# A change to a kernel

A Trainium2 kernel in Tile. Each change is traced through the code before it is run; then its result is given, and at the end why.

## The inputs

From the reference program:

~~~python
D_MODEL = 1024
BATCH = 1
SEQ = 512
DEPTH = 2
HEAD_DIM = 128
N_MEM_TOK = 256
MEM_HEADS = 4
MEM_W = MEM_HEADS * HEAD_DIM
A_GROUPS = ((128, 1), (512, 4), (2048, 16))
N_A_GROUPS = len(A_GROUPS)
A_HEADS = 8
A_W = A_HEADS * HEAD_DIM
B_Q_HEADS = 8
B_KV_HEADS = 2
B_GROUP = B_Q_HEADS // B_KV_HEADS
B_W = B_Q_HEADS * HEAD_DIM
B_KV_W = B_KV_HEADS * HEAD_DIM
MIX_W = A_W
BRANCH_W = MIX_W + MEM_W
IN_A = 3 * N_A_GROUPS * A_W + MEM_W + BRANCH_W
IN_B = B_W + 2 * B_KV_W + MEM_W + BRANCH_W
ROPE_THETA = 500000.0
ROT_DIM_A = HEAD_DIM // 4
AXIAL_THETA = 10000.0
GRID_W = 64
Q_BLOCK = 128
EPS = 1e-6
N_A = (DEPTH + 1) // 2
N_B = DEPTH // 2
kernel_name = 'hybrid_dilated_axial_gqa_encoder'
_drawn_inputs = setup_inputs
def setup_inputs(seed: int = 0) -> dict:
    key = jax.random.key(seed)
    ks = jax.random.split(key, 16)
    nrm = jax.random.normal
    f32 = jnp.float32
    return {
        'x': nrm(ks[0], (BATCH, SEQ, D_MODEL), f32),
        'mem': nrm(ks[1], (BATCH, N_MEM_TOK, D_MODEL), f32),
        'norm_g': 1.0 + 0.01 * nrm(ks[2], (DEPTH, D_MODEL), f32),
        'mem_norm_g': 1.0 + 0.01 * nrm(ks[3], (DEPTH, D_MODEL), f32),
        'w_mem_kv': nrm(ks[4], (DEPTH, D_MODEL, 2 * MEM_W), f32) * D_MODEL ** -0.5,
        'mem_qn_g': 1.0 + 0.01 * nrm(ks[5], (DEPTH, HEAD_DIM), f32),
        'mem_kn_g': 1.0 + 0.01 * nrm(ks[6], (DEPTH, HEAD_DIM), f32),
        'w_out': nrm(ks[7], (DEPTH, BRANCH_W, D_MODEL), f32) * BRANCH_W ** -0.5,
        'w_in_a': nrm(ks[8], (N_A, D_MODEL, IN_A), f32) * D_MODEL ** -0.5,
        'qn_a': 1.0 + 0.01 * nrm(ks[9], (N_A, N_A_GROUPS, HEAD_DIM), f32),
        'kn_a': 1.0 + 0.01 * nrm(ks[10], (N_A, N_A_GROUPS, HEAD_DIM), f32),
        'w_in_b': nrm(ks[11], (N_B, D_MODEL, IN_B), f32) * D_MODEL ** -0.5,
        'qn_b': 1.0 + 0.01 * nrm(ks[12], (N_B, HEAD_DIM), f32),
        'kn_b': 1.0 + 0.01 * nrm(ks[13], (N_B, HEAD_DIM), f32),
    }
def setup_inputs(seed=0):
    import zlib
    import numpy as np
    out = dict(_drawn_inputs(seed))
    spreads = {}
    factors = {'norm_g': 8.0,
     'mem_norm_g': 8.0,
     'mem_qn_g': 8.0,
     'mem_kn_g': 8.0,
     'qn_a': 8.0,
     'kn_a': 8.0,
     'qn_b': 8.0,
     'kn_b': 8.0}
    for name, (base, spread) in spreads.items():
        noise = np.random.default_rng([zlib.crc32(name.encode()), seed]).standard_normal(out[name].shape)
        drawn = base * np.exp(spread * noise) if base else spread * noise
        out[name] = __import__('jax').numpy.asarray(drawn.astype(out[name].dtype))
    for name, factor in factors.items():
        out[name] = (out[name] * factor).astype(out[name].dtype)
    return out
~~~

## The kernel

This version passes the check below. Parts that the changes do not touch are left out, as marked.

~~~python
import math
from contextlib import ExitStack
import numpy as np
import concourse.bass as bass
import concourse.tile as tile
from concourse import mybir
from concourse._compat import with_exitstack
F32 = mybir.dt.float32
F32R = mybir.dt.float32r
AF = mybir.ActivationFunctionType
ALU = mybir.AluOpType
AX = mybir.AxisListType
PSUM = bass.MemoryType.PSUM
DRAM = bass.MemoryType.DRAM
D, S, NM = 1024, 512, 256
# ... lines 16 to 28 stand in the diff
        self.urgent = []
        self.bulk = []
        self.after = []
    def spawn(self, gen, delay=0):
        self.urgent.append([self.slot + delay, gen])
    def later(self, gen, delay=0):
        self.bulk.append([self.slot + delay, gen])
    def late(self, f):
        self.after.append(f)
    def _step(self, q, t):
        try:
            t[0] = self.slot + max(1, next(t[1]))
        except StopIteration:
            q.remove(t)
    def tick(self, bulk=None):
        self.slot += 1
        for t in list(self.urgent):
            if t[0] <= self.slot:
                self._step(self.urgent, t)
        n = bulk or BULK
        for t in self.bulk[:ACTIVE]:
# ... lines 50 to 55 stand in the diff
    def drain(self):
        while self.urgent or self.bulk:
            self.tick(ACTIVE)
@with_exitstack
def trunk_kernel(ctx: ExitStack, tc: tile.TileContext, x, mem, wall, norm_g, mem_norm_g, gcol,
                 qn_a, kn_a, qn_b, kn_b, ident_d, mask_d, tab_a, tab_b, out):
    nc = tc.nc
    V, A, G, T = nc.vector, nc.scalar, nc.gpsimd, nc.tensor
    pool = ctx.enter_context(tc.tile_pool(name="pool", bufs=1))
    small = ctx.enter_context(tc.tile_pool(name="small", bufs=6))
    psum = ctx.enter_context(tc.tile_pool(name="psum", bufs=4, space=PSUM))
    dram = ctx.enter_context(tc.tile_pool(name="dram", bufs=4, space=DRAM))
    ctx.enter_context(tc.manual_schedule())
    drv = Driver()
    def big(dt=F32, name="big"):
        return pool.tile([128, 2048], dt, tag="big", name=name, bufs=NBIG)
    def m4(dt=F32, name="m4"):
        return pool.tile([128, 1024], dt, tag="m4", name=name, bufs=NM4)
    def s2(dt=F32, name="s2"):
        return pool.tile([128, 512], dt, tag="s2", name=name, bufs=NS2)
    def pj(name="pj"):
        return psum.tile([128, 512], F32, tag="pj", name=name, bufs=4)
    def at(name="at"):
        return psum.tile([128, 512], F32, tag="at", name=name, bufs=4)
    def sm(n, name):
        return small.tile([128, n], F32, tag="sm%d" % n, name=name)
    def split(hi, lo, src, act=True):
        if act:
            A.copy(hi, src)
        else:
            V.tensor_copy(hi, src)
        V.tensor_tensor(lo, src, hi.bitcast(F32), ALU.subtract)
    def mm3(o, lh, ll, rh, rl, start, stop):
        T.matmul(o, lh, rh, start=start, stop=False, skip_group_check=True)
        T.matmul(o, lh, rl, start=False, stop=False, skip_group_check=True)
# ... lines 91 to 97 stand in the diff
            d = g = 0
            for c, kind in enumerate(PLAN):
                base = len(self.items)
                if kind in GROUPS:
                    units, nb = GROUPS[kind]
                    for u in range(units):
                        for x in (2 * u, 2 * u + 1):
                            self.items.append((c, "P", x))
                            self.last.append(g + (u + 1) * nb - 1)
                            self.allocs.append(((c, "P", x), d, kind))
                            d += 1
# ... lines 109 to 115 stand in the diff
                            self.last.append(g)
                            self.need.append(len(self.items))
                            g += 1
# ... lines 119 to 170 left out
            return key in self.tile and (force or self.g - self.at[key] >= (LEAD if key[1][0] != "T" else 1))
# ... lines 172 to 194 left out
        def hi(self, force=False):
# ... lines 196 to 214 left out
        def ready(self, n):
            while self.n_lo < n:
                if self.n_hi == self.n_lo:
                    key = self.items[self.n_hi]
                    if key not in self.tile:
                        self.dma()
                    if key not in self.tile:
                        assert self.sum(True, key), (self.g, key)
                    assert self.hi(True), (self.g, key)
                self.lo()
# ... lines 225 to 237 left out
    W = Weights()
    def chunk(units, nb, group, evac):
        ps = [None] * nb
        for u in range(units):
            w = []
            for h, l in (W.take(), W.take()):
                w += [(h[:, k * 512:(k + 1) * 512], l[:, k * 512:(k + 1) * 512]) for k in range(2)]
            for b in range(nb):
                if u == 0:
                    ps[b] = pj()
                group(w, u, b, ps[b])
                W.advance()
                if u == units - 1:
# ... lines 251 to 257 stand in the diff
            t = snap[name, u] = s2(name="sn")
            A.copy(t, b)
            yield 1
            if name == "s3":
# ... lines 262 to 264 left out
                yield from ev("22", u, c)
        def add(q, name, u, b):
            t = snap[name, u]
            V.tensor_tensor(t, b, t, ALU.add)
            yield 1
# ... lines 270 to 275 stand in the diff
                wh, wo = [t.rearrange("p (k c) -> p k c", c=n) for t in W.take()]
                ah, al = act[a][:, 0], act[a][:, 1]
# ... lines 278 to 283 stand in the diff
                        kk = x * per + k
                        st, sp = fresh and kk == 0 and (units == 2 or b == 0), kk == 3
                        if tokens:
                            mm3(o, ah[:, kk, bs], al[:, kk, bs], wh[:, k], wo[:, k], st, sp)
# ... lines 288 to 295 left out
                drv.tick()
    def rstd_of(ss, n):
        r = sm(n, "rstd")
        e = sm(n, "mse")
        G.tensor_scalar(e, ss, EPS, None, ALU.add)
# ... lines 301 to 319 stand in the diff
            return self.tiles[part][4 * j // self.per][:, 4 * j % self.per:4 * j % self.per + 4, cs]
    def norm_1(xb, both=False):
        ss = sm(2, "ss")
        for j in range(2):
            jk = s2(name="sq")
# ... lines 325 to 331 left out
    def norm_2(xb, r, row, js=(0, 1)):
        for j in js:
            V.scalar_tensor_tensor(xb[j], xb[j], r, row[j], ALU.mult, ALU.mult)
    def turn4(src, hi, lo, mid=None):
        p = at("xT")
        for k in range(4):
            T.transpose(p[:, k * 128:(k + 1) * 128], src[:, k * 128:(k + 1) * 128], ident)
        if mid:
            mid()
        split(hi, lo, p.rearrange("p (k t) -> p k t", k=4))
    def norm_3(xb, dst, c0, j):
        cs = slice(c0, c0 + 128)
        turn4(xb[j], dst.block(0, j, cs), dst.block(1, j, cs))
    def nat(b):
        return lambda act, p, k: act.part[p][k][:, b * 128:(b + 1) * 128]
    NAT = [nat(b) for b in range(4)]
    def proj_t(act, sels, evac):
        def group(w, u, b, p):
            for k in range(4):
# ... lines 351 to 363 stand in the diff
            jk = small.tile([128, 128], F32, tag="junk", name="junk", bufs=2)
            A.activation(jk, p[:, j * 128:(j + 1) * 128], AF.Square, scale=QS, accum_out=ss[:, j:j + 1])
        return rstd_of(ss, n)
    def head_mul(p, r, n=4, dst=None):
        xn = (s2(name="xn") if dst is None else dst).rearrange("p (a b) -> p a b", a=4)
        V.tensor_tensor(xn[:, 0:n], p.rearrange("p (a b) -> p a b", a=4)[:, 0:n],
                        r[:, 0:n, None].to_broadcast([128, n, 128]), ALU.mult)
        return xn
    def transpose4(xn, n=4):
        p = at("qT")
        for j in range(n):
            T.transpose(p[:, j * 128:(j + 1) * 128], xn[:, j, :], ident)
        return p.rearrange("p (a b) -> p a b", a=4)
    gq_m = [gc[:, 6 + i:7 + i] for i in range(2)]
    gk_m = [gc[:, 8 + i:9 + i] for i in range(2)]
    def halves(t):
        return [t[:, 0:512], t[:, 512:1024]]
    def row_load(name, src, t=None):
        rows[name] = t or [s2(name="row") for _ in range(2)]
# ... lines 383 to 390 left out
    def row_keep(name, r):
        t = halves(m4(name="row"))
        for j in range(2):
            A.copy(t[j], r[j])
        rows[name] = t
    def row_spread(name):
        row_keep(name, row_bank(name))
# ... lines 398 to 404 stand in the diff
        yield 3
        row_spread("m")
        yield 1
        n = [norm_1(t[0])]
        yield 1
        n.append(norm_1(t[1]))
# ... lines 411 to 417 stand in the diff
            yield 1
        Ms[layer] = M
    def put_norm(q, gain, hi, lo):
        drv.late(lambda: A.activation(hi, q, AF.Copy, scale=gain))
        yield 1
        V.scalar_tensor_tensor(lo, q, gain, hi.bitcast(F32), ALU.mult, ALU.subtract)
    def mem_kv(layer, M):
        kt_ = [m4(F32R, "kmT").rearrange("p (h t) -> p h t", h=4) for _ in range(2)]
        vt_ = [m4(F32R, "vm").rearrange("p (b e) -> p b e", b=2) for _ in range(2)]
        def ev_k(b, p):
            r = head_sq(p)
            yield 1
            xn = head_mul(p, r)
            yield 1
            q = transpose4(xn)
            cs = slice(b * 128, (b + 1) * 128)
            yield from put_norm(q, gk_m[layer], kt_[0][:, :, cs], kt_[1][:, :, cs])
        def ev_v(b, p):
            A.copy(vt_[0][:, b], p)
            yield 1
            V.tensor_tensor(vt_[1][:, b], p, vt_[0][:, b].bitcast(F32), ALU.subtract)
# ... lines 439 to 447 stand in the diff
                        drv.late(lambda f=f, i=t - k: f(i))
                    else:
                        f(t - k)
            yield 1
    def mem_attn(qm, km, vm, put):
        sc, pr, pts, tp, oo = {}, {}, {}, {}, {}
        def score(i):
            h, b2 = divmod(i, 2)
            sp = sc[i] = at("sm").rearrange("p (b k) -> p b k", b=2)
            for j in range(2):
                cs = slice((2 * b2 + j) * 128, (2 * b2 + j + 1) * 128)
                mm3(sp[:, j, :], qm[h // 2][0][:, h % 2, cs], qm[h // 2][1][:, h % 2, cs], km[0][:, h, :], km[1][:, h, :], True, True)
        def top(i):
            pr[i] = (sm(2, "nmm"), sm(2, "denm"), s2(name="pm").rearrange("p (b k) -> p b k", b=2))
            V.tensor_reduce(pr[i][0], sc[i], axis=AX.X, op=ALU.max, negate=True)
        def exps(i):
            nm, den, pp = pr[i]
# ... lines 465 to 467 left out
        def scale(i):
            _, den, pp = pr[i]
            rd = sm(2, "rdm")
# ... lines 471 to 473 left out
        def turn(i):
            pp = pr.pop(i)[2]
# ... lines 476 to 481 left out
        def hi(i):
            A.copy(pts[i][0], tp[i])
        def lo(i):
# ... lines 485 to 494 left out
        def out_(i):
            h, b2 = divmod(i, 2)
            if b2:
                os = put(h)
                A.copy(os, oo.pop(h))
# ... lines 500 to 545 stand in the diff
    nc.scalar.dma_start(ident, ident_d)
    row0 = m4(name="row0")[0:1, :]
    nc.sync.dma_start(row0, norm_g[0:1, :])
    rows["x0"] = halves(row0)
    for c, n in enumerate(XW):
        nc.sync.dma_start(xt[c], xv[c])
        W.dma(n)
    tabA = s2(name="tabA")[:, 0:256].rearrange("p (b c d) -> p b c d", b=2, c=4)
    grA = s2(name="grA")[:, 0:192].rearrange("p (s c) -> p s c", s=6)
    nc.sync.dma_start(gc, gcol)
    nc.sync.dma_start(mask, mask_d)
# ... lines 557 to 591 stand in the diff
        V.tensor_scalar(gc[:, 6:8], gc[:, 6:8], QS, None, ALU.mult)
        V.memset(gk[0:32, :], 1.0)
        V.tensor_scalar(grA[:, 0:3], grA[:, 0:3], QS, None, ALU.mult)
        yield 1
        for cs_ in range(2):
            G.tensor_tensor(ropeA[:, cs_], tabA[:, cs_, :, None, :].to_broadcast([128, 4, 6, 32]),
                            grA[:, None].to_broadcast([128, 4, 6, 32]), ALU.mult)
            yield 1
    first = row_bank("x0", WARM)
# ... lines 601 to 618 stand in the diff
    drv.spawn(setup(), SET_AT)
    v0d = dram.tile([S, D], F32, name="v0d", bufs=1)
# ... lines 621 to 626 left out
    s_chunk(512, H, ev_v0, pre=second)
    km, vm = mem_kv(0, Ms[0])
    od = dram.tile([12, 128, S], F32, name="od", bufs=1)
    o_done = set()
# ... lines 631 to 635 left out
    qm = [[m4(F32R, "qm").rearrange("p (h t) -> p h t", h=2) for _ in range(2)] for _ in range(2)]
    seen = [0]
    def ev_qm(q, u, t):
# ... lines 639 to 641 left out
        head_mul(t, r, dst=t)
# ... lines 643 to 647 left out
        hi, lo = [v[:, :, i * 256:(i + 1) * 256] for v in qm[j]]
# ... lines 649 to 654 left out
        yield from mem_attn(qm, km, vm, lambda h, t=None: put_od(8 + h, t))
    drv.later(mem_a())
    def head_chunk(h):
# ... lines 658 to 661 left out
        n_done = [0]
# ... lines 663 to 671 left out
            ta = small.tile([128, 4, 32], F32, tag="ta", name="ta", bufs=2)
# ... lines 673 to 681 left out
            def put():
                if j:
                    A.activation(ks[:, 0, cs], p[:, 0], AF.Copy, scale=gk[:, 1:2])
                    V.tensor_scalar(ks[:, 1, cs], p[:, 1], gk[:, 2:3], None, ALU.mult)
                else:
                    A.copy(qs[:, :, cs], p[:, 1:3])
                    A.copy(qk0[:, 0].rearrange("p (a c) -> p c a", c=4)[:, b], p[:, 0])
                    V.tensor_scalar(qk0[:, 1].rearrange("p (a c) -> p c a", c=4)[:, b], p[:, 3], gk[:, 0:1], None, ALU.mult)
                n_done[0] += 1
# ... lines 691 to 694 left out
    def attn_a(h, qk0, qs, ks, v12, n_done):
# ... lines 696 to 771 left out
        rd = sm(8, "rd")
# ... lines 773 to 778 left out
        def scale(o):
# ... lines 780 to 789 left out
        def pv(o):
            oo = at("oo")
            for b in range(4):
                cs = slice(b * 128, (b + 1) * 128)
# ... lines 794 to 810 left out
        pv(1)
        yield Y[9]
# ... lines 813 to 852 stand in the diff
        if n:
            for j in range(2):
                nc.sync.dma_start(x1d[b][:, j * 512:(j + 1) * 512], x1[j])
# ... lines 856 to 898 stand in the diff
    nc.sync.dma_start(grB[:, 0], qn_b.to_broadcast([128, 128]))
    nc.sync.dma_start(grB[:, 1], kn_b.to_broadcast([128, 128]))
    def setup_b():
# ... lines 902 to 940 stand in the diff
            h, b = divmod(i, 4)
            qh, ql = qs_b[h // 4]
            cs = slice(b * 128, (b + 1) * 128)
            sc[i] = at("sb")
            mm3(sc[i], qh[h % 4 // 2][:, h % 2, cs], ql[h % 4 // 2][:, h % 2, cs], kbT[0][:, h // 4], kbT[1][:, h // 4], True, True)
        def top(i):
            pr[i] = sm(1, "nmb"), sm(1, "denb"), s2(name="pb")
            V.tensor_reduce(pr[i][0], sc[i], axis=AX.X, op=ALU.max, negate=True)
        def exps(i):
            nm, den, pp = pr[i]
            A.activation(pp, sc.pop(i), AF.Exp, bias=nm, accum_out=den)
        def scale(i):
# ... lines 953 to 959 stand in the diff
            if j == 0:
                pts[b2] = [m4(F32R, "pbT").rearrange("p (k q) -> p k q", k=4) for _ in range(2)]
            tp[i] = at("ptb").rearrange("p (k q) -> p k q", k=4)
            for k in range(4):
                T.transpose(tp[i][:, k, :], pp[:, k * 128:(k + 1) * 128], ident)
        def hi(i):
            b2, j = divmod(i, 2)
            A.copy(pts[b2][0][:, :, j * 128:(j + 1) * 128], tp[i])
        def lo(i):
# ... lines 969 to 979 left out
        def out_(i):
            h, b = divmod(i, 4)
            if b == 1:
                rs[h] = put_ob(h)
            if b % 2:
                A.copy(rs[h][:, (b - 1) * 128:(b + 1) * 128], oo.pop(i))
# ... lines 986 to 1020 stand in the diff
    return w.reshape(k // 256, 2, 128, 512).transpose(0, 2, 1, 3).reshape(k // 256, 128, 1024)
def _quarters(w):
    n = w.shape[1] // 2
    return [w[r * 512:(r + 1) * 512, c * n:(c + 1) * n].reshape(n // 256, 1024 // n, 128, n).transpose(0, 2, 1, 3).reshape(-1, 128, 1024)
            for r, c in ((1, 0), (0, 0), (0, 1), (1, 1))]
def _weights(w_in_a, w_in_b, w_mem_kv, w_out):
    wa, wb = w_in_a[0], w_in_b[0]
    out = []
# ... lines 1029 to 1054 stand in the diff
    def inv(dim, theta):
        e = -np.arange(0, dim, 2, dtype=np.float32) / np.float32(dim)
        return (np.float64(theta) ** e.astype(np.float64)).astype(np.float32)
    pos = np.arange(S)
# ... lines 1059 to 1072 left out
    mask = np.where(np.concatenate([ok_l, ok_s], axis=1), 0.0, -1e30).astype(np.float32)
    return np.eye(128, dtype=np.float32), mask, tab_a, tab_b
def _arrays(inputs):
    f = {k: np.asarray(v) for k, v in inputs.items()}
    ident, mask, tab_a, tab_b = _constants()
# ... lines 1078 to 1086 left out
def kernel(**inputs):
# ... lines 1088 to 1091 left out
    for name, a in _arrays(inputs).items():
        a = np.ascontiguousarray(a)
        arrays[f"in_{name}_dram"] = a
        args.append(nc.dram_tensor(f"in_{name}_dram", a.shape, mybir.dt.from_np(a.dtype), kind="ExternalInput").ap())
    args.append(nc.dram_tensor("out_0_dram", (S, D), F32, kind="ExternalOutput").ap())
# ... lines 1097 to 1100 left out
~~~

## The check

Each version is built for the chip and then run in the instruction-level simulator with its race detector on. The run must end, and the outputs must be finite and agree with the reference within bounds. A version can fail by a data race, a semaphore race, a deadlock, NaN or inf, wrong values, a read of memory that it has not written, or a refusal by the build. The simulator fills memory that was never written with NaN and refuses most reads of bytes that still belong to an earlier tile. Tile gives a tile its slot at its first write; tiles of one tag take their slots in the order in which the code first writes them, while other ready work may be reordered; a deadlock over slots is found when the kernel is built.

## Change 1, to the kernel above

~~~diff
--- before.py
+++ after.py
@@ -16,13 +16,15 @@
 EPS = 1e-6
 QS = 128 ** -0.5
 TCKW = {}
-NBIG, NM4, NS2, SCRATCH = 7, 22, 14, 2048
+Y_POOL, Y2 = ("S4", "S3", "22"), 0
+NBIG, NM4, NS2, SCRATCH = 7, 23, 13, 2048
 RING, LEAD = 4, 2
 LO_POOL, XW, BOTH = (), (1, 2, 0, 5), True
-BULK, ACTIVE, MEM_AT, SET_AT, WARM, MEM_B = 2, 2, 2, 15, 1, 6
+BULK, ACTIVE, MEM_AT, SET_AT, WARM, MEM_B, PREP_Y, ACC_AT, PREP_B, HALF, SC_POOL = 2, 2, 2, 15, 1, 12, 1, 4, 1, True, True
 Y = [3, 2, 2, 2, 3, 2, 2, 1, 1, 1]
-PLAN = ["W2"] + ["T2"] * 2 + ["W1", "W2s"] + ["W2"] * 7 + ["W1"] * 3 + ["O2"] * 2 + ["O1"] * 2 + ["T2b"] * 2 + ["T4"] * 7 + ["O2"] * 2 + ["O1"] * 2
-KEEP = {"T2": 6, "T2b": 4, "T4": 3, "O2": 4, "O1": 4, "W1": 8, "W2": 9, "W2s": 8}
+A_ORDER = "01234567mab"
+PLAN = ["W2"] + ["T2"] * 2 + ["W1", "W2s"] + ["W2" if c.isdigit() else "W1" for c in A_ORDER[1:]] + ["W2"] + ["O1"] * 2 + ["T2b"] * 2 + ["W1b"] * 7 + ["W2b"] + ["O1"] * 2
+KEEP = {"T2": 6, "T2b": 4, "O1": 4, "W1": 8, "W2": 9, "W2s": 8, "W1b": 7, "W2b": 8}
 class Driver:
     def __init__(self):
         self.slot = 0
@@ -50,6 +52,13 @@
             if n and t[0] <= self.slot:
                 self._step(self.bulk, t)
                 n -= 1
+        for f in self.after:
+            f()
+        self.after = []
+    def half(self):
+        for t in self.bulk[:1]:
+            if t[0] <= self.slot + 1:
+                self._step(self.bulk, t)
         for f in self.after:
             f()
         self.after = []
@@ -91,7 +100,7 @@
         T.matmul(o, ll, rh, start=False, stop=stop, skip_group_check=True)
     ORDER = ("21", "11", "T1", "T2", "22", "T3", "T4")
     SUMS = {"T1": ("12", "11", None), "T2": ("22", "T1", "T1"), "T3": ("22", "12", "12"), "T4": ("21", "T2", "21")}
-    GROUPS = {"T2": (2, 2), "T2b": (2, 2), "T4": (2, 4), "O2": (2, 4), "O1": (1, 4)}
+    GROUPS = {"T2": (2, 2), "T2b": (2, 2), "O1": (1, 4)}
     class Weights:
         def __init__(self):
             self.items, self.last, self.need, self.allocs, self.sums = [], [], [], [], []
@@ -109,7 +118,7 @@
                         self.need += [base + 2 * u + 2] * nb
                     g += units * nb
                 else:
-                    n = 1 if kind == "W1" else 2
+                    n = 1 if kind in ("W1", "W1b") else 2
                     for i, k in enumerate(ORDER):
                         for x in range(n):
                             self.items.append((c, k, x))
@@ -251,7 +260,7 @@
                     drv.spawn(evac(b, ps[b]), 2)
                 drv.tick()
     PRODUCTS = (("12", 0, True), ("11", 1, True), ("S1", 0, True), ("S2", 1, False), ("S4", 0, False), ("S3", 1, False), ("22", 0, True))
-    def s_chunk(n, act, ev, tokens=True, pre=None):
+    def s_chunk(n, act, ev, tokens=True, pre=None, half=False):
         units, per = n // 256, 1024 // n
         bank, snap = [None, None], {}
         def keep(name, u, b):
@@ -270,6 +279,8 @@
             yield from ev(q, u, t)
         after = ((keep, "z"), (add, "11", "z"), (keep, "s5"), (keep, "s2"), (add, "12", "s2"), (keep, "s3"), (add, "21", "s3"))
         for i, (a, s, fresh) in enumerate(PRODUCTS):
+            while a not in act:
+                drv.tick()
             if fresh:
                 bank[s] = [pj() for _ in range(units)]
             for x in range(units):
@@ -278,6 +289,8 @@
                 for b in range(2):
                     if pre and i == x == 0 and b:
                         pre()
+                    if half and b:
+                        drv.half()
                     o = bank[s][b] if units == 2 else bank[s][0][:, b * 256:(b + 1) * 256]
                     bs = slice(b * 128, (b + 1) * 128)
                     for k in range(per):
@@ -301,19 +314,20 @@
         G.tensor_tensor(r, e, half[:, 0:n], ALU.pow)
         return r
     ident = pool.tile([128, 128], F32, name="ident")
-    mask = pool.tile([128, 512], F32, name="mask")
     gc = pool.tile([128, 10], F32, name="gc")
     gk = pool.tile([128, 3], F32, name="gk")
-    ropeA = pool.tile([128, 2, 4, 6, 32], F32, name="ropeA")
+    tabs = pool.tile([128, 2048], F32, tag="tabs", name="tabs", bufs=1)
+    mask = tabs[:, 0:512]
+    ropeA = tabs[:, 512:2048].rearrange("p (c b s e) -> p c b s e", c=2, b=4, s=6)
     half = pool.tile([128, 8], F32, name="half")
     ones = pool.tile([1, 128], F32, name="ones")
     V.memset(half, -0.5)
     V.memset(ones, 1.0)
     A.activation(small.tile([128, 1], F32, tag="sm1", name="warm"), half[:, 0:1], AF.Exp)
     class Act:
-        def __init__(self, n, small_=False):
-            per = (1024 if small_ else 2048) // n
-            self.tiles = [[(m4 if small_ else big)(F32R, "act").rearrange("p (k t) -> p k t", k=per) for _ in range(8 // per)] for _ in range(2)]
+        def __init__(self, n):
+            per = 1024 // n
+            self.tiles = [[m4(F32R, "act").rearrange("p (k t) -> p k t", k=per) for _ in range(8 // per)] for _ in range(2)]
             self.part = [[t[:, k] for t in ts for k in range(per)] for ts in self.tiles]
             self.per = per
         def block(self, part, j, cs):
@@ -351,13 +365,26 @@
                 kk = 4 * u + k
                 mm3(p, sels[b](act, 0, kk), sels[b](act, 1, kk), w[k][0], w[k][1], kk == 0, kk == 7)
         chunk(2, len(sels), group, evac)
-    def proj_e(act, evac):
-        def group(w, u, b, p):
-            cs = slice(b * 128, (b + 1) * 128)
-            for k in range(4):
-                kk = 4 * u + k
-                mm3(p, w[k][0][:, cs], w[k][1][:, cs], act.part[0][kk], act.part[1][kk], kk == 0, kk == 7)
-        chunk(2, 4, group, evac)
+    def put_h(H, k, c, src, *mid):
+        if k not in H:
+            H[k] = big(F32R, "h" + k).rearrange("p (a k t) -> p a k t", a=2, k=4)
+        cs = slice(c * 128, (c + 1) * 128)
+        turn4(src, H[k][:, 0, :, cs], H[k][:, 1, :, cs], *mid)
+    def sums_h(H, top, low, c, sums):
+        (a11, a12), (a21, a22) = top, low
+        s1, s2_, s4 = s2(name="xs1"), s2(name="xs2"), s2(name="xs4")
+        V.tensor_tensor(s1, a21, a22, ALU.add)
+        yield 1
+        put_h(H, "S1", c, s1)
+        V.tensor_tensor(s2_, s1, a11, ALU.subtract)
+        G.tensor_tensor(a21, a11, a21, ALU.subtract)
+        G.tensor_tensor(s4, a12, s2_, ALU.subtract)
+        sums.append((s2_, s4, a21, a22))
+    def rest_h(H, sums):
+        for i, k in enumerate(("S2", "S4", "S3", "22")):
+            for c in range(2):
+                put_h(H, k, c, sums[c][i])
+            yield 1
     def head_sq(p, n=4):
         ss = sm(n, "hss")
         for j in range(n):
@@ -398,7 +425,7 @@
     Ms = {}
     def mem_norm(layer):
         row_load("m", mem_norm_g[layer:layer + 1, :])
-        t = [m4(name="m") for _ in range(2)] if layer == 0 else big(name="m").rearrange("p (b d) -> b p d", b=2)
+        t = [m4(name="m") for _ in range(2)]
         for b in range(2):
             nc.sync.dma_start(t[b], mem[b * 128:(b + 1) * 128])
         t = [halves(v) for v in t]
@@ -411,7 +438,7 @@
         norm_2(t[0], n[0], rows["m"])
         yield 1
         norm_2(t[1], n[1], rows["m"])
-        M = Act(NM, True) if layer == 0 else Act(NM)
+        M = Act(NM)
         for b in range(2):
             for j in range(2):
                 norm_3(t[b], M, b * 128, j)
@@ -439,9 +466,11 @@
         proj_t(M, NAT[:2], ev_k)
         proj_t(M, NAT[:2], ev_v)
         return kt_, vt_
-    def pipeline(n, *stages):
+    def pipeline(n, *stages, ready=None):
         last = max(k for k, _, _ in stages)
         for t in range(n + last):
+            while ready and t < n and not ready(t):
+                yield 1
             for k, f, late in stages:
                 if 0 <= t - k < n:
                     if late:
@@ -500,46 +529,112 @@
                 put(h, os)
         yield from pipeline(8, (0, score, 0), (4, pv, 0), (3, turn, 0), (2, scale, 0), (1, exps, 0),
                             (0, top, 1), (3, hi, 1), (3, lo, 1), (4, out_, 1))
-    def gate_chunk(os, first, ys, at_):
-        yt = []
-        for _ in range(4):
-            t = m4(F32R, "y")
-            yt.append((t[:, 0:512], t[:, 512:1024]))
-        def ev(b, p):
-            t = s2(name="th")
-            A.activation(t, p, AF.Tanh, scale=0.5)
-            yield 1
-            V.scalar_tensor_tensor(t, t, 1.0, p, ALU.add, ALU.mult)
-            while len(os) < first + 4:
+    def out_rest(ys, acc, done, evac):
+        for n in range(2):
+            def group(w, u, b, p):
+                cs = slice(b * 128, (b + 1) * 128)
+                while any(y is None for y in ys):
+                    drv.tick()
+                for k in range(4):
+                    mm3(p, ys[k][0][:, cs], ys[k][1][:, cs], w[k][0], w[k][1], k == 0, k == 3)
+            def ev(b, p, n=n):
+                V.tensor_tensor(acc[b][n], p, acc[b][n], ALU.add)
                 yield 1
-            V.scalar_tensor_tensor(t, t, 0.5, os[first + b], ALU.mult, ALU.mult)
-            yield 1
-            A.copy(yt[b][0], t)
-            yield 1
-            V.tensor_tensor(yt[b][1], t, yt[b][0].bitcast(F32), ALU.subtract)
-            ys[at_ + b] = yt[b]
-        proj_e(H, ev)
-    def out_proj(ys, src, evac, tiles):
-        acc = []
-        for b in range(4):
-            nc.sync.dma_start(tiles[b], src[b])
-            acc.append(halves(tiles[b]))
-        for first, units in ((0, 2), (8, 1)):
-            for n in range(2):
-                def group(w, u, b, p):
-                    cs = slice(b * 128, (b + 1) * 128)
-                    k0 = first + 4 * u
-                    while any(ys[k0 + k] is None for k in range(4)):
-                        drv.tick()
-                    for k in range(4):
-                        yh, yl = ys[k0 + k]
-                        mm3(p, yh[:, cs], yl[:, cs], w[k][0], w[k][1], u == k == 0, u == units - 1 and k == 3)
-                def ev(b, p, n=n, last=first > 0):
-                    V.tensor_tensor(acc[b][n], p, acc[b][n], ALU.add)
+                while (n, b) not in done:
                     yield 1
-                    if last:
-                        yield from evac(n, b, acc[b])
-                chunk(units, 4, group, ev)
+                yield from evac(n, b, acc[b])
+            chunk(1, 4, group, ev)
+    def gates(od, o_done):
+        ys, yf, y_done, YW = [None] * 4, [None, None], set(), {}
+        def gate(H, first, g, half=False):
+            yt = [[m4(F32R, "y").rearrange("p (h t) -> p h t", h=2) for _ in range(2)] for _ in range(2)] if g == 2 else None
+            if g < 2:
+                yf[g] = [m4(name="yf") for _ in range(2)]
+            def ev(q, u, t):
+                i, j = int(q[0]) - 1, int(q[1]) - 1
+                h0, ts = first + 2 * j, slice(i * 256, (i + 1) * 256)
+                while not {h0, h0 + 1} <= o_done:
+                    yield 1
+                o = s2(name="og")
+                nc.sync.dma_start(o.rearrange("p (h t) -> p h t", h=2), od[h0:h0 + 2, :, ts].rearrange("h p t -> p h t"))
+                th = s2(name="th")
+                A.activation(th, t, AF.Tanh, scale=0.5)
+                yield 1
+                V.scalar_tensor_tensor(t, th, 1.0, t, ALU.add, ALU.mult)
+                yield 1
+                if g < 2:
+                    V.scalar_tensor_tensor(yf[g][j][:, i * 512:(i + 1) * 512], t, 0.5, o, ALU.mult, ALU.mult)
+                    y_done.add((g, i, j))
+                    return
+                V.scalar_tensor_tensor(t, t, 0.5, o, ALU.mult, ALU.mult)
+                yield 1
+                tv = t.rearrange("p (h t) -> p h t", h=2)
+                A.copy(yt[j][0][:, :, ts], tv)
+                yield 1
+                V.tensor_tensor(yt[j][1][:, :, ts], tv, yt[j][0][:, :, ts].bitcast(F32), ALU.subtract)
+                y_done.add((g, i, j))
+                if {(2, 0, j), (2, 1, j)} <= y_done:
+                    for k in range(2):
+                        ys[2 * j + k] = (yt[j][0][:, k], yt[j][1][:, k])
+            s_chunk(256, H, ev, tokens=False, half=half)
+        def prep_y():
+            def wait(*gi):
+                while not {(g, i, j) for g, i in gi for j in range(2)} <= y_done:
+                    yield 1
+            def put(k, src):
+                t = big(F32R, "y" + k)
+                for j in range(2):
+                    js = slice(j * 512, (j + 1) * 512)
+                    lo = t[:, 1024 + j * 512:1024 + (j + 1) * 512]
+                    A.copy(t[:, js], src[j])
+                    (G if k in Y_POOL else V).tensor_tensor(lo, src[j], t[:, js].bitcast(F32), ALU.subtract)
+                YW[k] = t.rearrange("p (a k t) -> p a k t", a=2, k=4)
+            while None in yf:
+                yield 1
+            a11, a21, a12, a22 = [[yf[g][j][:, i * 512:(i + 1) * 512] for j in range(2)] for g in range(2) for i in range(2)]
+            yield from wait((1, 0))
+            put("12", a12)
+            yield 1
+            yield from wait((0, 0))
+            put("11", a11)
+            yield 1
+            yield from wait((0, 1), (1, 1))
+            s1 = [s2(name="ys") for _ in range(2)]
+            s2_ = [s2(name="ys") for _ in range(2)]
+            for j in range(2):
+                V.tensor_tensor(s1[j], a21[j], a22[j], ALU.add)
+            for j in range(2):
+                (V if Y2 == 0 else G).tensor_tensor(s2_[j], s1[j], a11[j], ALU.subtract)
+            yield 1
+            put("S1", s1)
+            yield 1
+            put("S2", s2_)
+            for j in range(2):
+                G.tensor_tensor(a12[j], a12[j], s2_[j], ALU.subtract)
+            for j in range(2):
+                G.tensor_tensor(a21[j], a11[j], a21[j], ALU.subtract)
+            yield 1
+            for k, src in (("S4", a12), ("S3", a21), ("22", a22)):
+                put(k, src)
+                yield 1
+        return gate, prep_y, YW, ys
+    def out_proj(YW, ys, src, evac, tiles, half=False):
+        acc, done = {}, set()
+        def load():
+            for i in range(2):
+                for u, t in enumerate(tiles()):
+                    nc.sync.dma_start(t, src[2 * i + u])
+                    acc[2 * i + u] = halves(t)
+                yield 2
+        def ev(q, u, t):
+            b, n = 2 * (int(q[0]) - 1) + u, int(q[1]) - 1
+            while b not in acc:
+                yield 1
+            V.tensor_tensor(acc[b][n], t, acc[b][n], ALU.add)
+            done.add((n, b))
+        drv.spawn(load(), ACC_AT)
+        s_chunk(512, YW, ev, half=half)
+        out_rest(ys, acc, done, evac)
     xv = x.rearrange("(p c) d -> c p d", c=4)
     xt = [m4(name="x") for _ in range(4)]
     rows = {}
@@ -557,35 +652,17 @@
     nc.sync.dma_start(tabA, tab_a.rearrange("p (b c d) -> p b c d", b=2, c=4))
     nc.sync.dma_start(grA[:, 0:3], qn_a[0:1, :, 0:32].to_broadcast([128, 3, 32]))
     nc.sync.dma_start(grA[:, 3:6], kn_a[0:1, :, 0:32].to_broadcast([128, 3, 32]))
-    H = {}
+    H, H2 = {}, {}
     xb = [halves(t) for t in xt]
     nst = {}
-    def put(k, c, src, *mid):
-        if c == 0:
-            H[k] = big(F32R, "h" + k).rearrange("p (a k t) -> p a k t", a=2, k=4)
-        cs = slice(c * 128, (c + 1) * 128)
-        turn4(src, H[k][:, 0, :, cs], H[k][:, 1, :, cs], *mid)
     def prep():
         norm_2(xb[2], nst[2], first)
         sums = []
-        def add(c):
-            (a11, a12), (a21, a22) = xb[c], xb[c + 2]
-            s1, s2_, s4 = s2(name="xs1"), s2(name="xs2"), s2(name="xs4")
-            V.tensor_tensor(s1, a21, a22, ALU.add)
-            yield 1
-            put("S1", c, s1)
-            V.tensor_tensor(s2_, s1, a11, ALU.subtract)
-            G.tensor_tensor(a21, a11, a21, ALU.subtract)
-            G.tensor_tensor(s4, a12, s2_, ALU.subtract)
-            sums.append((s2_, s4, a21, a22))
-        yield from add(0)
+        yield from sums_h(H, xb[0], xb[2], 0, sums)
         norm_2(xb[3], nst[3], first)
-        yield from add(1)
-        yield 1
-        for i, k in enumerate(("S2", "S4", "S3", "22")):
-            for c in range(2):
-                put(k, c, sums[c][i])
-            yield 1
+        yield from sums_h(H, xb[1], xb[3], 1, sums)
+        yield 1
+        yield from rest_h(H, sums)
     def setup():
         V.tensor_tensor(gk, gc[:, 0:3], gc[:, 3:6], ALU.mult)
         V.tensor_scalar(gk, gk, QS, None, ALU.mult)
@@ -601,18 +678,18 @@
     nst[0] = norm_1(xb[0], True)
     W.hi(True)
     norm_2(xb[0], nst[0], first, (1,))
-    put("12", 0, xb[0][1], W.lo)
+    put_h(H, "12", 0, xb[0][1], W.lo)
     nst[1] = norm_1(xb[1], BOTH)
     norm_2(xb[1], nst[1], first, (1,))
     norm_2(xb[0], nst[0], first, (0,))
     norm_2(xb[1], nst[1], first, (0,))
     def second():
-        put("12", 1, xb[1][1])
+        put_h(H, "12", 1, xb[1][1])
         W.hi(True)
-        put("11", 0, xb[0][0])
+        put_h(H, "11", 0, xb[0][0])
         nst[2] = norm_1(xb[2], BOTH)
         W.lo()
-        put("11", 1, xb[1][0])
+        put_h(H, "11", 1, xb[1][0])
         W.hi(True)
         nst[3] = norm_1(xb[3], BOTH)
     drv.spawn(prep(), 1)
@@ -813,40 +890,17 @@
         pv(0)
         yield 2
         put_od(h, rs)
-    for h in range(8):
-        drv.later(attn_a(h, *head_chunk(h)))
-    ys = [None] * 12
-    def gate_a(first, at_):
-        yt = [[m4(F32R, "y").rearrange("p (h t) -> p h t", h=2) for _ in range(2)] for _ in range(2)]
-        n_done = [0]
-        def ev(q, u, t):
-            i, j = int(q[0]) - 1, int(q[1]) - 1
-            h0, ts = first + 2 * j, slice(i * 256, (i + 1) * 256)
-            while not {h0, h0 + 1} <= o_done:
-                yield 1
-            o = s2(name="og")
-            nc.sync.dma_start(o.rearrange("p (h t) -> p h t", h=2), od[h0:h0 + 2, :, ts].rearrange("h p t -> p h t"))
-            th = s2(name="th")
-            A.activation(th, t, AF.Tanh, scale=0.5)
-            yield 1
-            V.scalar_tensor_tensor(t, th, 1.0, t, ALU.add, ALU.mult)
-            yield 1
-            V.scalar_tensor_tensor(t, t, 0.5, o, ALU.mult, ALU.mult)
-            yield 1
-            tv = t.rearrange("p (h t) -> p h t", h=2)
-            A.copy(yt[j][0][:, :, ts], tv)
-            yield 1
-            V.tensor_tensor(yt[j][1][:, :, ts], tv, yt[j][0][:, :, ts].bitcast(F32), ALU.subtract)
-            n_done[0] += 1
-            if n_done[0] == 4:
-                for k in range(4):
-                    ys[at_ + k] = (yt[k // 2][0][:, k % 2], yt[k // 2][1][:, k % 2])
-        s_chunk(256, H, ev, tokens=False)
-    gate_a(8, 0)
-    gate_a(0, 4)
-    gate_a(4, 8)
+    gate, prep_y, YW, ys = gates(od, o_done)
+    for c in A_ORDER:
+        if c.isdigit():
+            drv.later(attn_a(int(c), *head_chunk(int(c))))
+        else:
+            if c == "b":
+                drv.spawn(prep_y(), PREP_Y)
+            gate(H, *{"m": (8, 0), "a": (0, 1), "b": (4, 2)}[c])
     x1d = dram.tile([4, 128, D], F32, name="x1d", bufs=1)
     row_load("x1", norm_g[1:2, :])
+    x1b, sums_b = {}, []
     def ev_o(n, b, x1):
         if n == b == 0:
             row_spread("x1")
@@ -856,43 +910,19 @@
             r = norm_1(x1)
             yield 1
             norm_2(x1, r, rows["x1"])
-            yield 1
-            for j in range(2):
-                norm_3(x1, H2, b * 128, j)
+            x1b[b] = x1
+            yield 1
+            if b < 2:
+                put_h(H2, "12", b, x1[1])
+                put_h(H2, "11", b, x1[0])
+            else:
+                yield from sums_h(H2, x1b[b - 2], x1, b - 2, sums_b)
+            if b == 3:
+                yield 1
+                yield from rest_h(H2, sums_b)
     drv.spawn(mem_norm(1), MEM_B)
-    H2 = Act(S)
-    out_proj(ys, xv, ev_o, [m4(name="acc") for _ in range(4)])
-    H = H2
-    km, vm = mem_kv(1, Ms[1])
-    qm = [[m4(F32R, "qm").rearrange("p (h t) -> p h t", h=2) for _ in range(2)] for _ in range(2)]
-    def ev_qb(b, p):
-        r = head_sq(p)
-        yield 1
-        xn = head_mul(p, r)
-        yield 1
-        q = transpose4(xn)
-        cs = slice(b * 128, (b + 1) * 128)
-        for j in range(2):
-            drv.late(lambda j=j: A.activation(qm[j][0][:, :, cs], q[:, 2 * j:2 * j + 2], AF.Copy, scale=gq_m[1]))
-        yield 1
-        for j in range(2):
-            V.scalar_tensor_tensor(qm[j][1][:, :, cs], q[:, 2 * j:2 * j + 2], gq_m[1], qm[j][0][:, :, cs].bitcast(F32),
-                                   ALU.mult, ALU.subtract)
-    proj_t(H, NAT, ev_qb)
-    om, ob = [], []
-    pairs = {}
-    def put_pair(name, res):
-        def put(h, t=None):
-            if t is not None:
-                res.append(t)
-            elif h % 2 == 0:
-                pairs[name] = m4(name=name)
-                return pairs[name][:, 0:512]
-            else:
-                return pairs[name][:, 512:1024]
-        return put
-    drv.later(mem_attn(qm, km, vm, put_pair("om", om)), 3)
-    ropeB = [m4(name="ropeB").rearrange("p (c b e) -> p c b e", c=2, b=4) for _ in range(2)]
+    out_proj(YW, ys, xv, ev_o, lambda: [m4(name="acc") for _ in range(2)])
+    ropeB = pool.tile([128, 2048], F32, tag="tabs", name="tabs", bufs=1).rearrange("p (a c b e) -> p a c b e", a=2, c=2, b=4)
     tb_raw = s2(name="tbraw").rearrange("p (c b e) -> p c b e", c=2, b=4)
     nc.sync.dma_start(tb_raw, tab_b.rearrange("p (c b e) -> p c b e", c=2, b=4))
     grB = s2(name="grB")[:, 0:256].rearrange("p (a e) -> p a e", a=2)
@@ -902,39 +932,79 @@
         V.tensor_scalar(grB[:, 0], grB[:, 0], QS, None, ALU.mult)
         for qk in range(2):
             for cs_ in range(2):
-                G.tensor_tensor(ropeB[qk][:, cs_].rearrange("p b (h e) -> p b h e", h=2),
+                G.tensor_tensor(ropeB[:, qk, cs_].rearrange("p b (h e) -> p b h e", h=2),
                                 tb_raw[:, cs_, :, None, :].to_broadcast([128, 4, 2, 64]),
                                 grB[:, qk].rearrange("p (h e) -> p h e", h=2)[:, None].to_broadcast([128, 4, 2, 64]), ALU.mult)
         yield 1
     drv.spawn(setup_b(), 2)
-    def rope_b(xn, n, qk, b):
-        ta = s2(name="ta").rearrange("p (a b) -> p a b", a=4)
-        sb = s2(name="sb").rearrange("p (a b) -> p a b", a=4)
-        V.tensor_tensor(ta[:, 0:n], xn[:, 0:n], ropeB[qk][:, 0, b, None, :].to_broadcast([128, n, 128]), ALU.mult)
-        G.tensor_tensor(sb[:, 0:n], xn[:, 0:n], ropeB[qk][:, 1, b, None, :].to_broadcast([128, n, 128]), ALU.mult)
-        yield 1
-        V.tensor_tensor(xn[:, 0:n, 0:64], ta[:, 0:n, 0:64], sb[:, 0:n, 64:128], ALU.subtract)
-        V.tensor_tensor(xn[:, 0:n, 64:128], ta[:, 0:n, 64:128], sb[:, 0:n, 0:64], ALU.add)
-        yield 1
+    od_b = dram.tile([12, 128, S], F32, name="odb", bufs=1)
+    o_done_b = set()
+    def put_ob(i, t=None):
+        if t is None:
+            return s2(name="o")
+        nc.sync.dma_start(od_b[i], t)
+        o_done_b.add(i)
+    def turn_h(t):
+        p = at("qT")
+        for n in range(4):
+            m = n % 2 * 2 + n // 2
+            T.transpose(p[:, n * 128:(n + 1) * 128], t[:, m * 128:(m + 1) * 128], ident)
+        return p.rearrange("p (h t) -> p h t", h=2)
+    km, vm = mem_kv(1, Ms[1])
+    qm_b = [[m4(F32R, "qm").rearrange("p (h t) -> p h t", h=2) for _ in range(2)] for _ in range(2)]
+    seen_b = [0]
+    def ev_qmb(q, u, t):
+        i, j = int(q[0]) - 1, int(q[1]) - 1
+        r = head_sq(t)
+        yield 1
+        head_mul(t, r, dst=t)
+        yield 1
+        p = turn_h(t)
+        hi, lo = [v[:, :, i * 256:(i + 1) * 256] for v in qm_b[j]]
+        yield from put_norm(p, gq_m[1], hi, lo)
+        seen_b[0] += 1
+    s_chunk(256, H2, ev_qmb)
+    def mem_b():
+        while seen_b[0] < 4:
+            yield 1
+        yield from mem_attn(qm_b, km, vm, lambda h, t=None: put_ob(8 + h, t))
+    drv.later(mem_b())
+    def rope_b(t, qk, i):
+        def v(x):
+            return x.rearrange("p (b h e) -> p b h e", b=2, h=2)
+        ta, sb = s2(name="ta"), s2(name="sb")
+        V.tensor_tensor(v(ta), v(t), ropeB[:, qk, 0, 2 * i:2 * i + 2, None, :].to_broadcast([128, 2, 2, 128]), ALU.mult)
+        G.tensor_tensor(v(sb), v(t), ropeB[:, qk, 1, 2 * i:2 * i + 2, None, :].to_broadcast([128, 2, 2, 128]), ALU.mult)
+        yield 1
+        x, ta, sb = [y.rearrange("p (a e) -> p a e", a=4) for y in (t, ta, sb)]
+        V.tensor_tensor(x[:, :, 0:64], ta[:, :, 0:64], sb[:, :, 64:128], ALU.subtract)
+        V.tensor_tensor(x[:, :, 64:128], ta[:, :, 64:128], sb[:, :, 0:64], ALU.add)
+        yield 1
+    def ev_rot(t, qk, i, hi, lo):
+        r = head_sq(t)
+        yield 1
+        head_mul(t, r, dst=t)
+        yield from rope_b(t, qk, i)
+        p = turn_h(t)
+        drv.late(lambda: A.copy(hi, p))
+        yield 1
+        V.tensor_tensor(lo, p, hi.bitcast(F32), ALU.subtract)
     kbT = [m4(F32R, "kbT").rearrange("p (h t) -> p h t", h=2) for _ in range(2)]
     vb = [m4(F32R, "vb").rearrange("p (b e) -> p b e", b=4) for _ in range(2)]
-    def late_split(hi, lo, src):
-        drv.late(lambda: A.copy(hi, src))
-        yield 1
-        V.tensor_tensor(lo, src, hi.bitcast(F32), ALU.subtract)
-    def ev_kv(b, p):
-        r = head_sq(p, 2)
-        A.copy(vb[0][:, b], p[:, 256:512])
-        yield 1
-        xn = head_mul(p, r, 2)
-        V.tensor_tensor(vb[1][:, b], p[:, 256:512], vb[0][:, b].bitcast(F32), ALU.subtract)
-        yield from rope_b(xn, 2, 1, b)
-        q = transpose4(xn, 2)
-        cs = slice(b * 128, (b + 1) * 128)
-        yield from late_split(kbT[0][:, :, cs], kbT[1][:, :, cs], q[:, 0:2])
-    proj_t(H, NAT, ev_kv)
+    n_rot = [0]
+    def ev_kv(q, u, t):
+        i, j = int(q[0]) - 1, int(q[1]) - 1
+        if j:
+            hi, lo = [v[:, 2 * i:2 * i + 2] for v in vb]
+            tv = t.rearrange("p (b e) -> p b e", b=2)
+            A.copy(hi, tv)
+            yield 1
+            V.tensor_tensor(lo, tv, hi.bitcast(F32), ALU.subtract)
+        else:
+            yield from ev_rot(t, 1, i, *[v[:, :, i * 256:(i + 1) * 256] for v in kbT])
+        n_rot[0] += 1
+    s_chunk(256, H2, ev_kv, half=HALF)
     qs_b = []
-    put_ob = put_pair("ob", ob)
     def attn_b():
         sc, pr, pts, tp, rs, oo = {}, {}, {}, {}, {}, {}
         def score(i):
@@ -953,7 +1023,7 @@
             _, den, pp = pr[i]
             rd = sm(1, "rdb")
             V.reciprocal(rd, den)
-            V.tensor_scalar(pp, pp, rd, None, ALU.mult)
+            (G if SC_POOL else V).tensor_scalar(pp, pp, rd, None, ALU.mult)
         def turn(i):
             b2, j = divmod(i, 2)
             pp = pr.pop(i)[2]
@@ -986,35 +1056,31 @@
             if b == 3:
                 put_ob(h, rs[h])
         yield from pipeline(32, (0, score, 0), (4, pv, 0), (3, turn, 0), (2, scale, 0), (1, exps, 0),
-                            (0, top, 1), (3, hi, 1), (3, lo, 1), (4, out_, 1))
+                            (0, top, 1), (3, hi, 1), (3, lo, 1), (4, out_, 1),
+                            ready=lambda i: n_rot[0] >= 8 + i // 16 * 4)
     for kvh in range(2):
         qh, ql = [[m4(F32R, "qb").rearrange("p (h t) -> p h t", h=2) for _ in range(2)] for _ in range(2)]
-        def ev_q(b, p, qh=qh, ql=ql):
-            r = head_sq(p)
-            yield 1
-            xn = head_mul(p, r)
-            yield from rope_b(xn, 4, 0, b)
-            q = transpose4(xn)
-            cs = slice(b * 128, (b + 1) * 128)
-            for j in range(2):
-                drv.late(lambda j=j: A.copy(qh[j][:, :, cs], q[:, 2 * j:2 * j + 2]))
-            yield 1
-            for j in range(2):
-                V.tensor_tensor(ql[j][:, :, cs], q[:, 2 * j:2 * j + 2], qh[j][:, :, cs].bitcast(F32), ALU.subtract)
-        proj_t(H, NAT, ev_q)
+        def ev_q(q, u, t, qh=qh, ql=ql):
+            i, j = int(q[0]) - 1, int(q[1]) - 1
+            yield from ev_rot(t, 0, i, *[v[j][:, :, i * 256:(i + 1) * 256] for v in (qh, ql)])
+            n_rot[0] += 1
         qs_b.append((qh, ql))
+        s_chunk(256, H2, ev_q, half=HALF)
         if kvh == 0:
-            drv.later(attn_b(), 5)
-    ys = [None] * 12
-    gate_chunk(om, 0, ys, 0)
-    gate_chunk(ob, 0, ys, 4)
-    gate_chunk(ob, 4, ys, 8)
+            drv.later(attn_b())
+    gate, prep_y, YW, ys = gates(od_b, o_done_b)
+    gate(H2, 8, 0, HALF)
+    gate(H2, 0, 1, HALF)
+    drv.spawn(prep_y(), PREP_B)
+    gate(H2, 4, 2, HALF)
     ov = out.rearrange("(p c) d -> c p d", c=4)
     def ev_o2(n, b, o):
         nc.scalar.dma_start(ov[b][:, n * 512:(n + 1) * 512], o[n])
         yield 1
-    acc = [big(name="acc") for _ in range(2)]
-    out_proj(ys, x1d, ev_o2, [acc[b // 2][:, b % 2 * 1024:(b % 2 + 1) * 1024] for b in range(4)])
+    def acc_b():
+        t = big(name="acc")
+        return t[:, 0:1024], t[:, 1024:2048]
+    out_proj(YW, ys, x1d, ev_o2, acc_b, HALF)
     drv.drain()
 def _pieces(w):
     k = w.shape[0]
@@ -1029,26 +1095,25 @@
     def cols(w, *starts, n=512):
         out.append(_pieces(np.concatenate([w[:, s:s + n] for s in starts], axis=1)))
     def w_o(w):
-        for rows in ((slice(1024, 1536), slice(0, 512)), (slice(512, 1024),)):
-            for c in range(2):
-                out.append(_pieces(np.concatenate([w[r, c * 512:(c + 1) * 512] for r in rows], axis=0)))
+        out.extend(_quarters(np.concatenate([w[1024:1536], w[0:512]], axis=0)))
+        cols(w[512:1024], 0)
+        cols(w[512:1024], 512)
     out += _quarters(wa[:, 6144:7168])
     cols(w_mem_kv[0], 0)
     cols(w_mem_kv[0], 512)
     out += _quarters(wa[:, 9216:9728])
-    for h in range(8):
-        out += _quarters(np.concatenate([wa[:, s * 1024 + h * 128:s * 1024 + (h + 1) * 128] for s in (0, 1, 2, 3, 4, 5, 7, 8)], axis=1))
-    for s in (9728 + 1024, 9728, 9728 + 512):
-        out += _quarters(wa[:, s:s + 512])
+    for c in A_ORDER:
+        if c.isdigit():
+            h = int(c) * 128
+            out += _quarters(np.concatenate([wa[:, s * 1024 + h:s * 1024 + h + 128] for s in (0, 1, 2, 3, 4, 5, 7, 8)], axis=1))
+        else:
+            s = 9728 + {"m": 1024, "a": 0, "b": 512}[c]
+            out += _quarters(wa[:, s:s + 512])
     w_o(w_out[0])
     cols(w_mem_kv[1], 0)
     cols(w_mem_kv[1], 512)
-    cols(wb, 1536)
-    cols(wb, 1024)
-    cols(wb, 0)
-    cols(wb, 512)
-    for s in (2048 + 1024, 2048, 2048 + 512):
-        cols(wb, s)
+    for c in (1536, 1024, 0, 512, 2048 + 1024, 2048, 2048 + 512):
+        out += _quarters(wb[:, c:c + 512])
     w_o(w_out[1])
     return np.ascontiguousarray(np.concatenate(out, axis=0))
 def _constants():
~~~

### Trace

1. The hunks, in order.
   - Constants: `NM4` 22→23, `NS2` 14→13, a new `PLAN` driven by `A_ORDER`, and a new `KEEP`.
   - `Driver.half` steps one bulk task and flushes `after`.
   - `GROUPS` loses T4 and O2; W1b is added.
   - `s_chunk` gains `while a not in act` and `half`.
   - `mask` and `ropeA` become views of `tabs`. `Act` uses only m4.
   - `put_h`, `sums_h` and `rest_h` are lifted out of the layer 0 code. `mem_norm` moves to m4.
   - `pipeline` gains `ready`.
   - `gates`, `prep_y` and `out_proj` form a Strassen-like output product over `YW` (tag big).
   - `ev_o` fills `H2` as a dict. `ropeB` becomes the second tile of tag tabs.
   - Layer 1 mem-q, kv, q and gates use `s_chunk`, with outputs through `od_b`. The softmax scale of `attn_b` moves to G.
   - The host weight order changes to match.

2. Space. Old big+m4+s2: 7·8+22·4+14·2 = 172 KiB. New: 56+92+26 = 174 KiB. `tabs` is 8 KiB, which equals mask (2 KiB) plus ropeA (2·4·6·32·4 = 6 KiB). Growth is 2 KiB; the total cannot be formed from the printed lines.

3. Do plan and weight order agree? Layer 0 after W2s has seven W2, three W1, one W2, two O1. The host emits heads 1–7, m, a, b, then `_quarters` of the 1024x1024 concatenation, then two `cols`. `cols` on 512 rows gives 512//256 = 2 pieces, and O1 with one unit takes 2. Layer 1 has T2b twice, W1b seven times (the host loops over seven starts), W2b, O1 twice. The counts agree.

4. Is the output product algebra right? `yf[g][j][:, i*512...]` holds heads 2j,2j+1 of group g for token half i. The list order g, then i gives a11=(0,0), a21=(0,1), a12=(1,0), a22=(1,1). Group 0 is heads 8–11 and matches `w[1024:1536]`; group 1 is heads 0–3 and matches `w[0:512]`. Put: S1=a21+a22, S2=S1−a11, S4=a12−S2, S3=a11−a21. `sums_h` forms the same four. a12 is overwritten only after `put("12", a12)`, and a21 after s1. `ys` carries heads 4–7 against rows 512:1024. This closes.

5. Views. `YW[k]` is a=2, k=4, t=256, and `t[:, js]` puts j's two heads at k=2j,2j+1 with lo at +1024. In layer 1 a token-major t is (b, h, 128). `turn_h` for n=1 takes m=2, that is b=1, h=0, which lands at h=0, t 128:256. For n=2 it takes m=1, h=1, b=0. `vb` gets `2i:2i+2` blocks of 256 columns. `ropeB` 2·2·4·128 = 2048 elements fits tabs. These are right.

6. Can `a in act` be true while column c=1 is unwritten? For H2, "S1" is created at b=2 and completed at b=3. The last `ev` of `out_rest` starts 2 slots after its group; the printed yields give S1 at about slot 6 and "22" at about slot 10. `mem_kv(1)` spends 2·2·2 = 8 ticks, then product "12" and "11" two more, so S1 is read at about tick 10 and S2 at 11. `rest_h` writes both columns with no yield between. The margin is several ticks, with "12" and "11" needing only b=0,1.

7. Do seven big slots suffice? H has seven tiles, and `YW["12"]` needs H["12"] released. `prep_y` is stepped at gate b's first tick, after the b=0 group of "12" and the b=1 group. ScalarE then blocks on its copy until that matmul ends. Does the matmul need ScalarE? Its weights came from `W.take()` before the b loop and its pj bank is already held, so it proceeds.
   `put("11")` waits for product "11", whose matmuls are emitted before tick 2. Those matmuls need weights whose hi copy is on ScalarE. The hi schedule is in left-out lines; `LEAD` of 2 groups and KEEP of 8 suggest the split is earlier, but the printed lines do not prove it. A late split would be a cycle.
   S1 waits for y (0,1),(1,1), the latter from gate a's last evs, roughly tick 5, after product S1 at tick 3. S2, S4, S3 and "22" follow one per tick, after their products at ticks 4–7.

8. Refining step 7 for the later tiles: S2 put is near tick 7 (product tick 4), S4 near 8 (5), S3 near 9 (6), "22" near 10 (7). The puts follow their products by about three ticks, so none of them leads. Four pj banks allow the fresh "22" to start on the oldest bank, whose `keep` was long before. The cycle remains only if weight splits of these products are issued after the puts, which the left-out weight code decides.

9. `acc_b` in layer 1: at spawn + 4 ticks the first acc takes YW["12"], whose four groups (2x2) are emitted by tick 4. The second is at slot 6, with "11" ending at tick 4. The DMA waits on sync for groups emitted before it.

10. s2 slots: could waiting gate evs hold 12 of 13? Layer 1 gives 7 ticks and at most 21 bulk steps per chunk because of `half`. `attn_b` needs 36 steps, starts in the second q chunk and ends in gate b (g=2); gate a's heads 0–3 are done before its evs need them. Gate b's heads are done too. Few tiles wait. m4 for q at kvh=1: `mem_attn`'s 12 steps finish inside the first q chunk, so km, vm and qm_b (8 tiles) are free.

11. `tabs` reuse: ropeB's first write comes after `s_chunk` waited for `YW` and `out_rest` for ys, hence for all o_done, hence after every read of mask and ropeA was emitted. The tile release orders them. `half` as a parameter hides the tile only in functions that do not use it; `rstd_of` still sees the tile.

12. `G.tensor_scalar(pp, pp, rd, ...)` and the `Y_POOL` subtractions touch SBUF only; the Trainium skill's PSUM page forbids GpSimd only PSUM. `G` reads s2 and yf tiles, never t in PSUM. `half` flushes late copies before the lo subtraction that follows a yield, so hi is always first.

13. Weighing: layout, algebra, weight order and tags close. The riskiest access is the `prep_y` write into a big slot whose old tile is still to be read by gate b; the already issued weight splits and the held pj bank close it as far as printed. If anything fails, a slot deadlock comes first. The forecast is a pass.

Verdict before the run: it passes the check (chance of passing: 75 in 100).

### Result

The version deadlocked.

~~~text
DeadlockException: Deadlock detected!
Tile ptb_10101 (needed by I-10102, InstMatmult from kernel.py::1034) is waiting for a slot of tag 'at' of pool 'psum' (bufs=4); all of that tag's slots are held by ob_10086, qT_10036, qT_10041, sb_10082.
If the tiles on a line above must be live at the same time, raise bufs= for their tag or give some of them another tag.
  line 1162, in kernel: with tile.TileContext(nc) as tc:
~~~

## Trying a fix

The message says that `ptb_10101` needs an `at` slot while two `qT`, one `sb` and one `ob` hold all four. `qT_10041` follows `qT_10036` after four transposes, so two `ev_rot` generators turned together, likely for products "22" and "21". `ev_rot` leaves its copy to `drv.late` and its `lo` subtraction to a later step. An `attn_b` step comes between and writes `sb`, `ob`, `ptb`: five tiles. VectorE meets the pipeline's `lo` for `ptb` before the subtractions that release `qT`; ScalarE meets that `hi` before the readers of `sb` and `ob`. The change's `ev_rot` on `s_chunk` sets this off. A cure is that both `qT` reads precede the next bulk step, also one from `half`. Doing it in `ev_rot` covers q and kv and keeps four banks.

~~~diff
--- before.py
+++ after.py
@@ -987,7 +987,6 @@
         yield from rope_b(t, qk, i)
         p = turn_h(t)
-        drv.late(lambda: A.copy(hi, p))
-        yield 1
-        V.tensor_tensor(lo, p, hi.bitcast(F32), ALU.subtract)
+        split(hi, lo, p)
+        yield 1
     kbT = [m4(F32R, "kbT").rearrange("p (h t) -> p h t", h=2) for _ in range(2)]
     vb = [m4(F32R, "vb").rearrange("p (b e) -> p b e", b=4) for _ in range(2)]
~~~

Both reads of each `qT` now stand before any `attn_b` work of that tick, so `sb`, `ob` and `ptb` find slots even beside a previous `sb`, whose `exps` waits on nothing later. The kept `yield 1` leaves `n_rot` and all later steps at their old ticks. Values are unchanged. The remaining risk lies behind this point: big slots in the layer 1 `prep_y` and `acc_b`, and thirteen `s2` slots during the gates. A pass is likelier than not. Chance of passing: 72 in 100.

The patched version passed the check.

The run confirms that reading each turned tile at once removes the deadlock; no chip ran the patched version. It cures the fault and gives up the late copy: ScalarE now has it ahead of that tick's `exps`. `put_norm` keeps the open form, though `mem_b` waits for `seen_b` there. Products "22" and "21" and VectorE for `lo` were guesses at left-out lines. "the readers of `sb`" is too wide: `top` is flushed before `hi`; only `exps` comes after.

## Why change 1 failed

The try named `half` only in passing, yet it likely tipped the count. The message does not show whether the step that wrote `ptb_10101` came from `tick` or from `half`. `half` steps `bulk` and never `urgent`. A turned tile whose subtraction waits behind `yield 1` therefore stays held through a bulk step in `tick` and through another in `half`. The check fixes the rule that first writes of one tag keep code order; and here a slot frees only after its tile's last reader.

Before the change, one `ev_q` ran per group and only `tick` existed. It steps `urgent` before `bulk`, so the subtraction was traced ahead of the next tick's bulk step. A single turned tile beside one score, one output and one transpose tile just filled the tag. The change brought two turned tiles together and added a second stepping point. `split(hi, lo, p)` puts both readers ahead of either.

On a chip. The build stops while the instructions are being ordered, so no program exists and nothing reaches a chip.

The trace in hindsight. Step 12 came closest and stopped short: "`half` flushes late copies before the lo subtraction that follows a yield, so hi is always first". The data order is right. The step did not ask how long `p` keeps its `at` slot when `half` puts a bulk step into that yield.

Step 10 counted "21 bulk steps per chunk because of `half`", then looked only at s2 and m4. No step counted tag `at`, although its `bufs=4` and the `at(...)` calls in `turn_h`, `score` and `turn` are printed.

Steps 7 to 9 spent the deadlock search on big slots and weight splits. Step 13 named the class, "a slot deadlock comes first", but its claim that "layout, algebra, weight order and tags close" was false for the tags, and its forecast of a pass was wrong. It was also wrong to call the `prep_y` write into a big slot the riskiest access. The big-slot question was not a fault: the patched version passed with `prep_y` and its `put` calls unchanged.

To carry over. When a change adds a scheduling point, or lets more tiles of one tag be open together, count the slots of each shared tag over that point. Where the count exceeds `bufs`, check that enough of the held tiles have last readers that do not stand, on their engine, behind work that waits for the new tile.
